# A change to a kernel

A Trainium2 kernel in raw Bass. Each change is traced through the code before it is run; then its result is given, and at the end why.

## The inputs

From the reference program:

~~~python
D_MODEL = 1024
BATCH = 1
SEQ = 256
DEPTH = 1
MIX_WIDTH = D_MODEL
PLE_DIM = 256
DA_WIDTH = MIX_WIDTH // 2
DA_HEADS = 4
DA_V_DIM = DA_WIDTH // DA_HEADS
DA_HEAD_DIM = DA_V_DIM // 2
ROT_DIM = DA_HEAD_DIM // 4
ROPE_THETA = 500000.0
Q_BLOCK = 128
HG_WIDTH = MIX_WIDTH - DA_WIDTH
HG_HEADS = 4
HG_KEY_DIM = HG_WIDTH // HG_HEADS
HG_VAL_DIM = HG_WIDTH // HG_HEADS
CHUNK = 64
D_FF = 2816
CONV_WIDTH = 3
EPS = 1e-6
IN_SPLIT_SIZES = (
    DA_HEADS * 2 * DA_HEAD_DIM,
    DA_HEADS * 2 * DA_HEAD_DIM,
    DA_HEADS * DA_V_DIM,
    HG_HEADS * HG_KEY_DIM,
    HG_HEADS * HG_KEY_DIM,
    HG_HEADS * HG_KEY_DIM,
    HG_HEADS * HG_VAL_DIM,
    HG_HEADS * HG_VAL_DIM,
)
IN_COLS = sum(IN_SPLIT_SIZES)
IN_SPLIT_POINTS = tuple(int(c) for c in np.cumsum(IN_SPLIT_SIZES)[:-1])
HEAD_DIM = 64
FOX_HEADS = 8
DSA_HEADS = 8
IDX_HEADS = 8
IDX_DIM = 32
TOPK_MAX = 256
ROPE_FRACTION = 4
N_SUBLAYERS = 3
NORM_EPS = 1e-6
FOX_WIDTH = FOX_HEADS * HEAD_DIM
def setup_inputs(seed=0):
    out = dict(first_inputs(seed))
    for name, value in second_inputs(seed + 1).items():
        if name != "x":
            out[name + "_2"] = value
    return out
def setup_inputs(seed=0):
    import zlib
    import numpy as np
    out = dict(_drawn_inputs(seed))
    spreads = {}
    factors = {'lam_q1': 8.0,
     'lam_k2': 2.871,
     'hg_lb_gamma': 3.599,
     'hg_norm_g': 2.838,
     'ffn_conv_b': 5.91,
     'norm_ple_g': 7.328,
     'ada_b_2': 3.561,
     'norm_g_2': 4.03,
     'fox_f_bias_2': 64.0,
     'fox_qk_g_2': 8.0,
     'dsa_qk_g_2': 8.0}
    for name, (base, spread) in spreads.items():
        noise = np.random.default_rng([zlib.crc32(name.encode()), seed]).standard_normal(out[name].shape)
        drawn = base * np.exp(spread * noise) if base else spread * noise
        out[name] = jnp.asarray(drawn.astype(out[name].dtype))
    for name, factor in factors.items():
        out[name] = (out[name] * factor).astype(out[name].dtype)
    return out
~~~

## The kernel

This version passes the check below. Parts that the changes do not touch are left out, as marked.

~~~python
from contextlib import ExitStack
import numpy as np
import concourse.bass as bass
from concourse import mybir
ALU = mybir.AluOpType
ACT = mybir.ActivationFunctionType
F32 = mybir.dt.float32
F32R = mybir.dt.float32r
I32 = mybir.dt.int32
BF16 = mybir.dt.bfloat16
AXX = mybir.AxisListType.X
P = 128
S = 256
TT = S // P
D = 1024
KT = D // P
FF = 2816
FSTEP = FF // 256
ADA_UNITS = FSTEP
ADA_TAIL = (9 * D - 256 * FSTEP - 512 * FSTEP) // 256
MOD_AT = [0, 2 * FSTEP, 6 * FSTEP, 9 * KT]
# ... lines 22 to 49 left out
          ("final", 8), ("subln", 1), ("hgnorm", 1)]
ROWS_B = [("ada_b", 72), ("norm_g", 24), ("c", 8), ("gamma", 16), ("foxg", 2), ("dsag", 2)]
def offsets(rows):
    at, out = 0, {}
    for name, n in rows:
        out[name] = at
        at += n
    return out, at
COL_A, NROW_A = offsets(ROWS_A)
COL_B, NROW_B = offsets(ROWS_B)
# ... lines 60 to 66 stand in the diff
    p = np.arange(P)
    def part(name):
        at = CONST_AT[name]
        return out[:, at:at + dict(CONST)[name]]
    part("ident")[p, p] = 1.0
    for name, period, half in (("rotA", 64, 8), ("rotI", 32, 4)):
        for m in range(P):
            if m % period < half:
                part(name)[m + half, m] = -1.0
            elif m % period < 2 * half:
                part(name)[m - half, m] = 1.0
    part("mean64")[:, :] = (p[:, None] // 64 == p[None, :] // 64) / 64.0
    part("causal")[:, P:] = np.where(p[None, :] <= p[:, None], 0.0, BIG)
    part("admit")[:, P:] = np.where(p[None, :] // 64 <= p[:, None] // 64, 0.0, BIG)
    for n, b in enumerate(LEVELS[1:]):
        same = p[:, None] // b == p[None, :] // b
        halves = p[:, None] // (b // 2) != p[None, :] // (b // 2)
# ... lines 84 to 89 stand in the diff
        if m % 64 < 16:
            part("freq")[m, 0] = f_a[m % 8]
        if m % 32 < 8:
            part("freq")[m, 1] = f_i[m % 4]
    return out
def two_blocks(nc, A, out):
    with ExitStack() as ctx:
        def sb(name, shape, dt=F32):
            return ctx.enter_context(nc.sbuf_tensor(name, [P] + shape, dt))
        def ps(name, shape):
            return ctx.enter_context(nc.psum_tensor(name, [P] + shape, F32))
        sems = {}
        def sem(name):
            if name not in sems:
                sems[name] = ctx.enter_context(nc.semaphore(name))
            return sems[name]
# ... lines 106 to 108 left out
        adacc = sb("adacc", [512])
# ... lines 110 to 125 left out
        ones = sb("ones", [P])
# ... lines 127 to 134 left out
        def region(start=0):
            at = [start]
            def take(*shape):
                n = int(np.prod(shape))
                v = scr[:, at[0]:at[0] + n]
                at[0] += n
                assert at[0] <= SCR, at[0]
                if len(shape) == 2:
                    return v.rearrange("p (a b) -> p a b", b=shape[1])
                if len(shape) == 3:
                    return v.rearrange("p (a b c) -> p a b c", b=shape[1], c=shape[2])
                if len(shape) == 4:
                    return v.rearrange("p (a b c d) -> p a b c d", b=shape[1], c=shape[2], d=shape[3])
                return v
            return take
        psA = ps("psA", [4, 512])
        psX = ps("psX", [4, 512])
# ... lines 152 to 154 left out
        psS = psX[:, 3, :]
        accv = psA[:, :, :].rearrange("p a (b c) -> p (a b) c", b=2)
        def acc(o):
            return psA[:, o % 4, S * (o // 4):S * (o // 4) + S]
        def cst(name, n=None):
            at = CONST_AT[name]
            return con[:, at:at + (n or dict(CONST)[name])]
        ident = cst("ident")
        rotA, rotI, mean64 = cst("rotA"), cst("rotI"), cst("mean64")
# ... lines 164 to 179 left out
        take = region()
        xtok = take(TT, D)
        ptok = take(TT, S)
        rowsA, rowsB = take(P), take(P)
        take = region((6 * 4 + 8 + 8) * S)
        posi = take(3, S)
        ang, kr, red = take(3, S), take(3, S), take(3, S)
        lamr = take(4, 64)
        lamp = take(2, 64)
        take = region()
        qT, kT = take(4, S), take(4, S)
        dvt, hvt = take(TT, 512), take(TT, 512)
        hqT, gT = take(4, S), take(4, S)
        lf = take(8, S)
        kin = nb
        E = take(8, TT, 129)
        qk = [take(2, 1024) for _ in range(2)]
# ... lines 197 to 204 left out
        rot1 = adacc[:, :]
        hn_sq = at_qk[0].rearrange("p (h s) -> p h s", h=8)[:, 0:4]
        hn_rt = at_qk[0].rearrange("p (h s) -> p h s", h=8)[:, 4:8]
        hn_of = at_qk[1].rearrange("p (h s) -> p h s", h=8)[:, 0:4]
        take = region()
        f_t, f_g, f_a = take(2, S), take(2, S), take(2, S)
        f_s = take(2, 512)
        adar = [take(2048) for _ in range(2)]
        nb2 = take(KT, S)
        gsq = take(KT, P)
# ... lines 215 to 220 stand in the diff
        fvt = take(TT, 512)
        dkT, ikT, iqT = take(S), take(S), take(2, S)
        dvt2, iwt = take(TT, 64), take(TT, 8)
        gaS, gbS = take(KT, S), take(KT, S)
        Fc = take(S)
        m_sq, m_rt, m_xn = take(512), take(512), take(512)
        m_p = [take(384) for _ in range(3)]
        m_w = [take(384) for _ in range(2)]
        lgs = [m_w[0][:, 0:S], m_w[1][:, 0:S], m_p[0][:, 0:S]]
        m_d = [take(2, P) for _ in range(2)]
        m_s = take(160)
        sc0, sc1 = take(P), take(S)
        top8 = take(8)
# ... lines 234 to 239 left out
        def chunk_src(w, c0, cols=256):
            return w.rearrange("(k p) n -> p k n", p=P)[:, :, c0:c0 + cols]
# ... lines 242 to 244 left out
        def _(sp):
            def load(b, srcs, i=0):
                if b >= RING:
                    sp.wait_ge(sem("lo_ready"), b - 2 + 3 * i)
                for n, (dst, src) in enumerate(srcs):
                    sp.dma_start(dst, src).then_inc(sem(f"raw{b % 3}"), 16)
            def cols(b, w, c0):
                return [(kview(raw[b % 3], KT), chunk_src(w, c0))]
            def rows2(b, w, r0):
                rows = slice(r0, r0 + 256) if isinstance(r0, int) else bass.ds(r0, 256)
                return [(kview(raw[b % 3], 2), w[rows, :].rearrange("(k p) n -> p k n", p=P))]
            def coldyn(b, w, c0):
                if isinstance(c0, int):
                    return cols(b, w, c0)
                return [(kview(raw[b % 3], KT), w.rearrange("(k p) n -> p k n", p=P)[:, :, bass.ds(c0, 256)])]
# ... lines 260 to 275 left out
            for table, at, dst in ((ROWS_A, COL_A, rowsA), (ROWS_B, COL_B, rowsB)):
                for name, cnt in table:
                    if name in rows:
                        sp.dma_start(dst[at[name]:at[name] + cnt, :], rows[name]).then_inc(small_load, 16)
# ... lines 280 to 292 left out
            for j in range(2, 16):
                what, c0 = IN1_COLS[j]
                if what in ("hv", "dv"):
                    half, c0 = j % 2, c0 - 256 * (j % 2)
                    load(j, [(kview(raw[j % 3], 4), A["w_in"][0].rearrange("(k p) n -> p k n", p=P)[:, 4 * half:4 * half + 4, c0:c0 + 512])])
                else:
                    load(j, cols(j, A["w_in"][0], c0))
# ... lines 300 to 302 left out
            def ada(u, tile, r=0, cols=256, k0=0, ks=KT):
                if not (isinstance(u, int) and u == 0):
                    sp.wait_ge(sem(f"ada{r}_used"), u)
                c0 = P * tile
                c = slice(c0, c0 + cols) if isinstance(c0, int) else bass.ds(c0, cols)
                sp.dma_start(kview(adar[r], ks), adaw[:, k0:k0 + ks, c]).then_inc(sem(f"ada{r}_loaded"), 16)
            def ada_unit(u):
                ada(u, 2 * u)
            def ada_group(g, r):
                ada(g if r else g + ADA_UNITS, MOD_AT[1] + 4 * g, r, 512, 4 * r, 4)
            def ada_tail(v):
                ada(2 * FSTEP + v, MOD_AT[2] + 2 * v)
            def ffn(b, w1, w3, w2, piece, peel):
# ... lines 316 to 332 left out
                with sp.Fori(peel, FSTEP - 2) as i:
                    step(i, peel == 1)
                step(FSTEP - 2, peel == 1)
                load(b + 32, rows2(b + 32, w2, 256 * (FSTEP - 1)))
# ... lines 337 to 339 left out
            def group(i, n):
# ... lines 341 to 347 left out
            for j in range(4):
                load(PGATE + j, cols(PGATE + j, A["w_ple_gate"][0], 256 * j))
                if j == 0:
                    ada_unit(FSTEP - 1)
            ada_group(0, 0)
            ada_group(0, 1)
            ffn(FFN2, *(A[f"ffn1_{w}_2"][0] for w in ("w1", "w3", "w2")), group, 1)
            wi = A["w_in_2"][0]
            for j, (what, c0) in enumerate(IN2_COLS):
                n = IN2 + j
                if what == "misc":
                    load(n, [(kview(raw[n % 3], KT)[:, :, at:at + w], chunk_src(wi, c, w)) for at, c, w in MISC[c0]])
                else:
                    load(n, cols(n, wi, c0))
                if j < 2:
                    ada_group(FSTEP - 1, j)
# ... lines 364 to 368 left out
            ffn(FFN3, *(A[f"ffn2_{w}_2"][0] for w in ("w1", "w3", "w2")), tail, ADA_TAIL)
# ... lines 370 to 380 left out
        def _(act):
            a_ = nc.scalar
            def hi(b, i=0):
                if isinstance(i, int) and b + 3 * i >= CHUNKS:
# ... lines 385 to 389 left out
            def squares(m, ks, need):
                for k in ks:
# ... lines 392 to 395 left out
            def norm(m, need, shift, meanwhile=None, first=0):
# ... lines 397 to 401 left out
                act.wait_ge(sem("mean_ready"), m + 1)
                if m == 3:
                    a_.activation(rootv[:, :], psW[:, 2, 0:S], ACT.Ln, bias=eps2).then_inc(sem("ln_done"), 1)
                else:
                    a_.activation(rootv[:, :], psS[:, 0:S], ACT.Ln, bias=eps).then_inc(sem("ln_done"), 1)
                act.wait_ge(sem("ln_done"), m + 1)
# ... lines 408 to 412 left out
                if m == 3:
                    act.wait_ge(sem("mean1_ready"), 1)
                    a_.activation(rootv[:, :], psS[:, 0:S], ACT.Ln, bias=eps).then_inc(sem("final_ln"), 1)
# ... lines 416 to 421 left out
            act.wait_ge(sem("small_set"), 1)
# ... lines 423 to 446 left out
            for j, (what, c0) in enumerate(IN1_COLS[:BESIDE1]):
# ... lines 448 to 557 left out
            def ffn(b, f, before_last=None):
                def gate(i):
                    if f == 0:
                        act.wait_ge(sem("conv_ready"), i + 1)
                    else:
                        act.wait_ge(sem("wt_used"), b + 3 * i + (1 if isinstance(i, int) and i == 0 else 0))
                    a_.activation(f_g, f_t if f == 0 else psW[:, 0, :].rearrange("p (a s) -> p a s", a=2),
                                  ACT.Gelu if f == 0 else ACT.Silu).then_inc(sem("ge_ready"), 1)
                def hidden_hi(i, q=0):
                    act.wait_ge(sem("actf_ready"), FSTEP * f + i + 1)
                    a_.copy(oh[:, q:q + 2, :], f_a).then_inc(sem("fhi_ready"), 1)
                def step(i):
                    hi(b + 5, i)
                    act.wait_ge(sem("actf_ready"), FSTEP * f + i + 1)
                    gate(i + 1)
                    if isinstance(i, int):
# ... lines 574 to 582 left out
                if f:
                    act.wait_ge(sem("actf_ready"), FSTEP * f)
# ... lines 585 to 588 left out
                with act.Fori(0, FSTEP - 2) as i:
                    step(i)
                step(FSTEP - 2)
# ... lines 592 to 616 left out
            def head_rms(n):
# ... lines 618 to 622 left out
                a_.activation(m_rt[:, 0:w], psS[:, 0:w], ACT.Ln, bias=eps).then_inc(sem("m_ln"), 1)
                act.wait_ge(sem("m_ln"), n + 1)
                a_.activation(m_rt[:, 0:w], m_rt[:, 0:w], ACT.Exp, scale=-0.5).then_inc(sem("m_root"), 1)
            def evict(j):
                what, c0 = IN2_COLS[j]
# ... lines 628 to 644 left out
                elif what == "fv":
                    a_.copy(fvt[:, :, c0 - 1024:c0 - 768], two).then_inc(sem("in2_read_act"), 1)
# ... lines 647 to 649 left out
            for j in range(FOX):
# ... lines 651 to 654 left out
                if j == 3:
                    act.wait_ge(sem("mc_tr"), 1)
                    tok = psS[:, 0:S].rearrange("p (t c) -> p t c", t=2)
# ... lines 658 to 678 left out
            def heads_out(tag, base):
                for c in range(2):
                    act.wait_ge(sem(f"{tag}_pv"), 4 * c + 4)
                    dst = slice(4 * base + 2 * c, 4 * base + 2 * c + 2)
                    a_.copy(oh[:, dst, :], psA[:, 2 + c, :].rearrange("p (a s) -> p a s", a=2)).then_inc(sem(f"{tag}_ohi"), 1)
# ... lines 684 to 738 left out
        def _(dve):
            v_ = nc.vector
            chain = [0, 0, 0]
            def link(ins):
                chain[0] += 1
                ins.then_inc(sem("dve_link"), 1)
                dve.wait_ge(sem("dve_link"), chain[0] + chain[1] * chain[2])
            def lo(b, i=0):
                if isinstance(i, int) and b + 3 * i >= CHUNKS:
                    return
                dve.wait_ge(sem("hi_ready"), b + 1 + 3 * i)
# ... lines 750 to 756 stand in the diff
                                             colB("norm_g", 8 * s, 8), ALU.add, ALU.mult))
            def norm(m, gain, shift):
                dve.wait_ge(sem("root_ready"), m + 1)
                def low(k):
                    dve.wait_ge(sem("hhi_ready"), KT * m + k + 1)
                    v_.scalar_tensor_tensor(hl[:, k, :], nb[:, k, :], shift(k), hh[:, k, :].bitcast(F32),
                                            ALU.add, ALU.subtract).then_inc(sem("hlo_ready"), 1)
                for k in range(KT):
                    v_.scalar_tensor_tensor(nb[:, k, :], xT[:, k, :], gain(k), rstd[:, :],
                                            ALU.mult, ALU.mult).then_inc(sem("hs_ready"), 1)
# ... lines 767 to 770 left out
            v_.memset(ones[:, :], 1.0)
# ... lines 772 to 777 left out
            v_.memset(eps, EPS).then_inc(sem("small_set"), 1)
            dve.wait_ge(sem("cols_tr"), 1)
            v_.tensor_copy(colsA[:, :], psS[:, 0:NROW_A])
            v_.tensor_copy(colsB[:, :], psS[:, P:P + NROW_B]).then_inc(sem("cols_ready"), 1)
# ... lines 782 to 794 left out
            link(v_.tensor_tensor(mx, ge[:, :, 0, :], ge[:, :, 1, :], ALU.add))
# ... lines 796 to 798 left out
            v_.tensor_scalar(omlb, lb, -1.0, 1.0, ALU.mult, ALU.add).then_inc(sem("lb_ready"), 1)
# ... lines 800 to 805 left out
            def angles(part):
                magic = 12582912.0
                c1 = 6.28125
                c2 = float(np.float32(int((2 * np.pi - c1) * 2 ** 18) / 2 ** 18))
                c3 = float(np.float32(2 * np.pi - c1 - c2))
                if part == 0:
                    dve.wait_ge(sem("pos_loaded"), 128)
                    dve.wait_ge(sem("con_loaded"), 16)
                    freq = cst("freq")
                    v_.tensor_scalar(negid[:, :], ident, -1.0, None, ALU.mult)
                    link(v_.tensor_copy(ang, posi.bitcast(I32)))
                    v_.tensor_scalar(ang[:, 0:2, :], ang[:, 0:2, :], freq[:, 0:1], None, ALU.mult)
                    link(v_.tensor_scalar(ang[:, 2, :], ang[:, 2, :], freq[:, 1:2], None, ALU.mult))
                elif part == 1:
                    link(v_.tensor_scalar(kr, ang, float(1 / (2 * np.pi)), magic, ALU.mult, ALU.add))
                    link(v_.tensor_scalar(kr, kr, -magic, None, ALU.add))
                elif part == 2:
                    link(v_.scalar_tensor_tensor(red, kr, -c1, ang, ALU.mult, ALU.add))
                    link(v_.scalar_tensor_tensor(red, kr, -c2, red, ALU.mult, ALU.add))
                else:
                    link(v_.scalar_tensor_tensor(red, kr, -c3, red, ALU.mult, ALU.add))
# ... lines 827 to 835 left out
            def diffs(n):
# ... lines 837 to 847 left out
                B = LEVELS[n - 1]
# ... lines 849 to 865 left out
            def place(n):
                dve.wait_ge(sem("lev_mm"), n + 1)
                dve.wait_ge(sem("lev_placed"), n)
                for t in range(TT):
                    src = psA[:, 2 * (n % 2) + t, :].rearrange("p (h s) -> p h s", h=4)
                    m = cst("levels")[:, (n - 2) * P:(n - 1) * P] if n <= 7 else ident
# ... lines 872 to 874 left out
            nlev = len(LEVELS) + 2
# ... lines 876 to 881 left out
            def rotary(dst, src, rot, table, width, tmp):
# ... lines 883 to 887 left out
                link(v_.tensor_tensor(dst, src, c, ALU.mult))
                return v_.tensor_tensor(dst, dst, tmp, ALU.add)
# ... lines 890 to 896 left out
            for j, (what, c0) in enumerate(IN1_COLS[:BESIDE1]):
# ... lines 898 to 911 left out
                if j == 3:
                    v_.memset(E[:, :, :, 0:1], 0.0)
                    for d in range(4):
                        dve.wait_ge(sem("lf_ready"), d + 1)
                        for t in range(TT):
                            v_.tensor_tensor_scan(E[:, d, t, 1:129], ones[:, :], lf[:, d, P * t:P * t + P], 0.0, ALU.mult, ALU.add)
                if j == 4:
                    dve.wait_ge(sem("in1_read_act"), 4)
                    dve.wait_ge(sem("ksum_ready"), 1)
                    for h in range(4):
                        ins = v_.scalar_tensor_tensor(ksum[:, h, :], kin[:, 4 + h, :], omlb[:, 4 + h:5 + h], ksum[:, h, :],
                                                      ALU.mult, ALU.add)
                    ins.then_inc(sem("ksum_ready"), 1)
                    for i in range(2):
                        v_.tensor_tensor_reduce(lamp[:, i, :], lamr[:, 2 * i, :], lamr[:, 2 * i + 1, :], 1.0, 0.0,
                                                ALU.mult, ALU.add, lamt[:, i:i + 1]).then_inc(sem("lam_ready"), 1)
                    for d in range(4, 8):
                        dve.wait_ge(sem("lf_ready"), d + 1)
                        for t in range(TT):
                            ins = v_.tensor_tensor_scan(E[:, d, t, 1:129], ones[:, :], lf[:, d, P * t:P * t + P], 0.0,
                                                        ALU.mult, ALU.add)
                    link(ins)
                if j == 5:
# ... lines 935 to 937 left out
                    link(v_.tensor_tensor(kb, Eb[:, :, :, 0:128], kb, ALU.add))
                    diffs(0)
                if j == 6:
                    dve.wait_ge(sem("lam_exp"), 1)
                    v_.scalar_tensor_tensor(nlam, lamt[:, 3:4], -LAMBDA_INIT, lamt[:, 2:3], ALU.add,
# ... lines 943 to 947 left out
            def da_max(n):
                dve.wait_ge(sem("da_sc"), n + 1)
                sc = psX[:, 2 + n % 2, :].rearrange("p (m k) -> p m k", m=2)
                v_.tensor_reduce(da_s[:, 2 * n:2 * n + 2], sc, AXX, ALU.max, negate=True).then_inc(sem("da_max"), 1)
# ... lines 952 to 1003 left out
            for j in range(4):
                if j:
                    lo(OUT1 + j + 2)
                if j < 3:
                    dve.wait_ge(sem("wt_used"), OUT1 + j + 1)
                    x = xT[:, 2 * j:2 * j + 2, :]
                    v_.tensor_tensor(x, x, psW[:, j % 3, :].rearrange("p (a s) -> p a s", a=2), ALU.add).then_inc(sem("x_ready"), 1)
            dve.wait_ge(sem("out1_half"), 1)
            v_.tensor_tensor(xT[:, 6, :], xT[:, 6, :], psW[:, 0, 0:S], ALU.add).then_inc(sem("x_ready"), 1)
            dve.wait_ge(sem("wt_used"), OUT1 + 4)
            v_.tensor_tensor(xT[:, 7, :], xT[:, 7, :], psW[:, 1, 0:S], ALU.add).then_inc(sem("x_ready"), 1)
            gatep = psW[:, 0, :].rearrange("p (a s) -> p a s", a=2)
            upp = psW[:, 1, :].rearrange("p (a s) -> p a s", a=2)
            def conv(f, nb_, i, first):
                dve.wait_ge(sem("wt_used"), nb_ + 1 + 3 * i)
                if first:
                    dve.wait_ge(sem("ge_ready"), FSTEP * f + i + first)
                for t in range(2):
                    def tap(j):
                        if isinstance(i, int):
                            return colsA[:, 22 * j + 2 * (i + first) + t:22 * j + 2 * (i + first) + t + 1]
                        return colsA[:, bass.ds(2 * i + (22 * j + 2 * first + t), 1)]
                    ft = f_t[:, t, :]
                    link(v_.tensor_scalar(ft, gatep[:, t, :], tap(1), tap(3), ALU.mult, ALU.add))
                    link(v_.scalar_tensor_tensor(ft[:, 1:S], gatep[:, t, 0:S - 1], tap(0), ft[:, 1:S], ALU.mult, ALU.add))
                    ins = v_.scalar_tensor_tensor(ft[:, 0:S - 1], gatep[:, t, 1:S], tap(2), ft[:, 0:S - 1], ALU.mult, ALU.add)
                ins.then_inc(sem("conv_ready"), 1)
            def ada_piece(u, r=0, ks=KT, group=None):
                dve.wait_ge(sem(f"ada{r}_loaded"), 16 * (group if r else u) + 16)
                if r:
# ... lines 1034 to 1041 stand in the diff
                    if r == 0 and k == 0:
                        ins = v_.tensor_scalar(acc, w[:, k, :], c, None, ALU.mult)
                    else:
                        ins = v_.scalar_tensor_tensor(acc, w[:, k, :], c, acc, ALU.mult, ALU.add)
# ... lines 1046 to 1051 stand in the diff
                if f > 0 or first:
                    dve.wait_ge(sem("flo_ready"), FSTEP * f + i + first)
                v_.tensor_tensor(f_a, f_g, upp, ALU.mult).then_inc(sem("actf_ready"), 1)
            def hidden_lo(f, i, first, q=0):
                dve.wait_ge(sem("fhi_ready"), FSTEP * f + 1 + i + first)
                dve.wait_ge(sem("actf_ready"), FSTEP * f + 1 + i + first)
                v_.tensor_tensor(ol[:, q:q + 2, :], f_a, oh[:, q:q + 2, :].bitcast(F32), ALU.subtract).then_inc(sem("flo_ready"), 1)
            def piece(f, i, part):
                if f == 0 and part:
                    ada_piece(i + 1)
                if f == 1:
                    ada_piece(i + 1 + FSTEP, part, 4, i + 1)
                if f == 2 and part and isinstance(i, int) and i + 1 < ADA_TAIL:
                    ada_piece(i + 1 + 2 * FSTEP)
            def step(f, b, i):
                last = isinstance(i, int) and i == FSTEP - 2
                if f == 0:
                    conv(f, b + 2, i, 1)
                lo(b + 5, i)
                piece(f, i, 0)
                hidden(f, b + 3, i, 1)
                if last:
                    hidden_lo(f, i, 1, 2)
                    piece(f, i, 1)
                lo(b + 6, i)
                if not last:
                    piece(f, i, 1)
# ... lines 1079 to 1085 stand in the diff
                dve.wait_ge(sem("gate_rows_set"), 2)
                dve.wait_ge(sem("x_rows_set"), 2)
                for g in range(4):
                    half = slice(512 * (g % 2), 512 * (g % 2) + 512)
                    dve.wait_ge(sem("rows_done"), g + 1)
                    link(v_.tensor_tensor(part_sum[:, g, :], psA[:, g, :], grow[:, half], ALU.mult))
                    y = xrow[:, g // 2, half]
                    v_.tensor_tensor(y, y, part_sum[:, g, :], ALU.add).then_inc(sem("out_ready"), 1)
            def ffn(b, f, gate):
                lo(b + 2)
                if f == 0:
                    conv(f, b, 0, 0)
                piece(f, -1, 0)
                lo(b + 3)
                hidden(f, b + 1, 0, 0)
                piece(f, -1, 1)
                lo(b + 4)
                hidden_lo(f, 0, 0)
# ... lines 1104 to 1110 stand in the diff
                    step(f, b, i)
                assert chain[0] - start == links, (chain[0] - start, links)
                chain[0], chain[1], chain[2] = start + links * (FSTEP - 2), 0, 0
                if f == 2:
                    half_gate(f)
                    for k in range(KT):
                        v_.tensor_scalar(gdiag[:, k // 4, P * (k % 4):P * (k % 4) + P], ident, modT[:, 64 + k:65 + k], None,
                                         ALU.mult).then_inc(sem("gate_diag"), 1)
                step(f, b, FSTEP - 2)
                if f == 1:
# ... lines 1121 to 1126 left out
                for k in range(KT):
                    if k < KT - 1:
                        dve.wait_ge(sem("acc_done"), (KT - 1) * f + k + 1)
                    else:
                        dve.wait_ge(sem("wt_used"), b + 33)
                    if gate is None:
                        ins = v_.tensor_tensor(xT[:, k, :], xT[:, k, :], acc(k), ALU.add)
                    else:
                        ins = v_.scalar_tensor_tensor(xT[:, k, :], acc(k), gate(k), xT[:, k, :], ALU.mult, ALU.add)
                    ins.then_inc(sem("x_ready"), 1)
                lo(b + 34)
            norm(1, lambda k: colA("norm_ffn", k), lambda k: zero)
# ... lines 1139 to 1145 stand in the diff
            link(v_.tensor_scalar(gain_s, gain_s, eps, 1.0 / D, ALU.add, ALU.mult))
            for k in range(KT):
                v_.tensor_scalar(gsq[:, k, :], ones[:, :], gain_s[:, k:k + 1], None, ALU.mult).then_inc(sem("gsq_ready"), 1)
            for j in range(4):
                lo(PGATE + j + 2)
                dve.wait_ge(sem("pg_sig"), j + 1)
                dve.wait_ge(sem("wt_used"), PLE + 1)
                if j == 3:
                    for t in range(2):
                        dve.wait_ge(sem("pg_sig"), 4 + t)
                        sg = f_s[:, 1, S * t:S * t + S]
                        link(v_.tensor_tensor(sg, sg, accv[:, 6 + t, :], ALU.mult))
                        v_.tensor_tensor(xT[:, 6 + t, :], xT[:, 6 + t, :], sg, ALU.add).then_inc(sem("x_ready"), 1)
# ... lines 1159 to 1162 left out
                v_.tensor_tensor(xT[:, v, :], xT[:, v, :], sg, ALU.add).then_inc(sem("x_ready"), 1)
# ... lines 1164 to 1170 left out
            def normed(n):
# ... lines 1172 to 1175 left out
                if what == "dq":
                    dst = dqT[:, 2 * n - 10:2 * n - 8, :].rearrange("p a s -> p (a s)")
                    src = dst
                else:
                    dst = dkT if what == "misc" else {"fq": fqT, "fk": fkT}[what][:, 2 * (n // 3):2 * (n // 3) + 2, :].rearrange("p a s -> p (a s)")
                    src = psW[:, NORM_AT[n] % 3, 0:w]
                v_.scalar_tensor_tensor(dst, src, gain, m_rt[:, 0:w], ALU.mult, ALU.mult).then_inc(sem("in2_read_dve"), 1)
            for j in range(FOX):
# ... lines 1184 to 1193 left out
                if j == 3:
                    dve.wait_ge(sem("in2_read_act"), 1)
                    v_.tensor_scalar(lgs[0][0:8, :], mcT[0:8, :], ffb, None, ALU.add).then_inc(sem("ff_x"), 1)
                if j == 5:
# ... lines 1198 to 1201 left out
                    link(v_.tensor_tensor_scan(Fc[0:8, :], one[0:8, :].broadcast_to([8, S]), lgs[2][0:8, :], 0.0, ALU.mult, ALU.add))
# ... lines 1203 to 1205 left out
                    for t in range(4):
                        ins = v_.tensor_scalar(Fb[:, t, :], Fone, cst("sel")[:, t:t + 1], None, ALU.mult)
                    ins.then_inc(sem("F_ready"), 1)
            def rotate_pairs(n):
# ... lines 1210 to 1214 left out
                r = psS[:, 0:512].rearrange("p (a s) -> p a s", a=2) if two else psS[:, 0:S]
                rotary(x, x, r, table, 2 if two else 1,
                       m_xn.rearrange("p (a s) -> p a s", a=2) if two else m_xn[:, 0:S]).then_inc(sem("rot2_done"), 1)
            def head_max(tag, h, bias0, bias1):
# ... lines 1219 to 1222 left out
                for qt in range(2):
# ... lines 1224 to 1226 left out
                    link(v_.tensor_tensor_reduce(v, s, b, 1.0, -3e38, ALU.add, ALU.max, m_s[:, c:c + 1]))
# ... lines 1228 to 1236 left out
            def out_lo(tag, base):
                for c in range(2):
                    dve.wait_ge(sem(f"{tag}_ohi"), c + 1)
                    dst = slice(4 * base + 2 * c, 4 * base + 2 * c + 2)
                    v_.tensor_tensor(ol[:, dst, :], psA[:, 2 + c, :].rearrange("p (a s) -> p a s", a=2),
                                     oh[:, dst, :].bitcast(F32), ALU.subtract).then_inc(sem(f"{tag}_olo"), 1)
            causal = cst("causal")
# ... lines 1244 to 1259 left out
            for qt in range(2):
# ... lines 1261 to 1263 left out
                for h in range(8):
# ... lines 1265 to 1267 left out
                    else:
                        ins = v_.scalar_tensor_tensor(sc, r, iwt[:, qt, h:h + 1], sc, ALU.mult, ALU.add)
# ... lines 1270 to 1274 left out
                link(v_.tensor_tensor(d, d, cst("admit")[:, P:2 * P], ALU.add))
# ... lines 1276 to 1290 left out
            for c in range(2):
# ... lines 1292 to 1294 left out
                for t in range(2):
# ... lines 1296 to 1305 left out
                    v_.tensor_tensor(mg, ga, gb, ALU.add).then_inc(sem("mg_ready"), 1)
# ... lines 1307 to 1310 left out
            for j in range(4):
# ... lines 1312 to 1316 left out
                for t in range(2):
# ... lines 1318 to 1321 left out
                    v_.scalar_tensor_tensor(xT[:, k, :], y, modT[:, 40 + k:41 + k],
                                            xT[:, k, :], ALU.mult, ALU.add).then_inc(sem("x_ready"), 1)
# ... lines 1324 to 1326 left out
        def _(pe):
            def have(b, i=0):
                pe.wait_ge(sem("lo_ready"), b + 1 + 3 * i)
            def mm3(dst, ws, w, xh, xl, start, stop):
                wh, wl = (w(kview(b, ws[1])) for b in (whi[ws[0] % 3], wlo[ws[0] % 3]))
                pe.matmul(dst, wh, xh, start=start, stop=False, skip_group_check=True)
                pe.matmul(dst, wh, xl, start=False, stop=False, skip_group_check=True)
                return pe.matmul(dst, wl, xh, start=False, stop=stop, skip_group_check=True)
            def mm3t(dst, ws, w, xh, xl, start, stop):
                wh, wl = (w(kview(b, ws[1])) for b in (whi[ws[0] % 3], wlo[ws[0] % 3]))
                pe.matmul(dst, xh, wh, start=start, stop=False, skip_group_check=True)
                pe.matmul(dst, xh, wl, start=False, stop=False, skip_group_check=True)
                return pe.matmul(dst, xl, wh, start=False, stop=stop, skip_group_check=True)
# ... lines 1340 to 1351 left out
            def gemm_pair(b, banks, m, warm=0):
                for _w in range(warm):
                    pe.matmul(psW[:, 2, :], zeros[:, :], zeros[:, 0:1].broadcast_to([P, 512]), start=True, stop=True, skip_group_check=True)
                for n in range(2):
                    have(b + n)
                    wh, wl = (kview(x, KT) for x in (whi[(b + n) % 3], wlo[(b + n) % 3]))
                    for k in range(KT):
                        if n == 0:
                            pe.wait_ge(sem("hhi_ready"), KT * m + k + 1)
                        for t in range(2):
                            dst = banks[n][:, 256 * t:256 * t + 256]
                            pe.matmul(dst, wh[:, k, P * t:P * t + P], hh[:, k, :], start=(k == 0 and t == 0), stop=False, skip_group_check=True)
                            pe.matmul(dst, wl[:, k, P * t:P * t + P], hh[:, k, :], start=False, stop=False, skip_group_check=True)
                for n in range(2):
                    wh = kview(whi[(b + n) % 3], KT)
                    for k in range(KT):
                        if n == 0:
                            pe.wait_ge(sem("hlo_ready"), KT * m + k + 1)
                        for t in range(2):
                            ins = pe.matmul(banks[n][:, 256 * t:256 * t + 256], wh[:, k, P * t:P * t + P], hl[:, k, :],
                                            start=False, stop=(k == KT - 1), skip_group_check=True)
# ... lines 1373 to 1380 left out
            def gemm_half(b, dst, t):
                if t == 0:
                    have(b)
                for k in range(KT):
                    ins = mm3(dst, (b, KT), lambda w: w[:, k, P * t:P * t + P], hh[:, k, :], hl[:, k, :], k == 0, k == KT - 1)
# ... lines 1386 to 1401 left out
            def mean(m, k):
                pe.wait_ge(sem("sq_ready"), KT * m + k + 1)
                ins = pe.matmul(psS[:, 0:S], ones1k[:, :], nb[:, k, :], start=(k == 0), stop=(k == KT - 1),
                                skip_group_check=True)
                if k == KT - 1:
                    ins.then_inc(sem("mean_ready"), 1)
# ... lines 1408 to 1417 left out
            pe.transpose(psS[:, 0:NROW_A], rowsA[0:NROW_A, :], ident[0:NROW_A, 0:NROW_A])
            pe.transpose(psS[:, P:P + NROW_B], rowsB[0:NROW_B, :], ident[0:NROW_B, 0:NROW_B]).then_inc(sem("cols_tr"), 1)
            pe.wait_ge(sem("cols_ready"), 1)
            pe.wait_ge(sem("small_set"), 1)
# ... lines 1422 to 1427 left out
            nlev = len(LEVELS) + 2
            def level(n):
# ... lines 1430 to 1433 left out
                for t in range(TT):
                    for h in range(4):
# ... lines 1436 to 1440 left out
                        ins = pe.matmul(psA[:, 2 * (n % 2) + t, P * h:P * h + P], k[:, h, P * t:P * t + P], q[:, h, P * tq:P * tq + P],
                                        start=True, stop=True, skip_group_check=True)
# ... lines 1443 to 1449 left out
            def scores(n, m):
# ... lines 1451 to 1456 left out
                pe.matmul(psX[:, 2 + n % 2, 256 * m:256 * m + 256], qT[r, h, P * qt:P * qt + P], kT[r, h, :],
                          start=(m == 0), stop=True, skip_group_check=True).then_inc(sem("da_sc" if m else "da_sc0"), 1)
# ... lines 1459 to 1477 left out
            def hg_out(half):
                for h in (2 * half, 2 * half + 1):
                    for t in range(TT):
                        ins = pe.matmul(psA[:, 2 + half, 256 * (h % 2):256 * (h % 2) + 256], hvt[:, t, P * h:P * h + P],
                                        AT[:, t, h, :], start=(t == 0 and h % 2 == 0), stop=(t == 1), skip_group_check=True)
# ... lines 1483 to 1488 left out
            def da_pt(n):
# ... lines 1490 to 1492 left out
                for kt in range(2):
                    for m in range(2):
                        ins = pe.matmul(psA[:, n % 2, P * kt:P * kt + P], da_p[n % 3][:, m, P * kt:P * kt + P],
                                        da_d[n % 3][:, m, :], start=(kt == 0 and m == 0), stop=(m == 1), skip_group_check=True)
                ins.then_inc(sem("da_pt"), 1)
            def da_pv(h):
                pe.wait_ge(sem("da_wt"), 2 * h + 2)
                pe.wait_ge(sem("hg_of"), h // 2 + 1)
                for kt in range(2):
                    ins = pe.matmul(psA[:, 2 + h // 2, 256 * (h % 2):256 * (h % 2) + 256], dvt[:, kt, P * h:P * h + P],
                                    da_w[h % 2][:, kt, :], start=(kt == 0 and h % 2 == 0), stop=(kt == 1), skip_group_check=True)
                ins.then_inc(sem("da_oh"), 1)
            def out_piece(j, t, ks, start, stop):
                have(OUT1 + j)
                for k in ks:
                    ins = mm3(psW[:, j, 256 * t:256 * t + 256], (OUT1 + j, KT), lambda w: w[:, k, P * t:P * t + P],
                              oh[:, k, :], ol[:, k, :], start and t == 0 and k == ks[0], stop and k == ks[-1])
# ... lines 1510 to 1566 left out
                            ol[:, q + k, P * t:P * t + P], False, stop)
            def down(b, i, f, first):
                have(b, i)
                pe.wait_ge(sem("flo_ready"), FSTEP * f + i + first)
                if f == 2:
                    for g in range(4):
                        for k in range(2):
                            ins = row_products(b, g, k, 0, False)
                    ins.then_inc(sem("wt_used"), 1)
                    return
                for o in range(KT):
# ... lines 1578 to 1595 stand in the diff
                pe.wait_ge(sem(acc_free[0]), acc_free[1])
                for a in range(4):
                    pe.matmul(psA[:, a, :], zeros[:, :], zeros[:, 0:1].broadcast_to([P, 512]), start=True, stop=False, skip_group_check=True)
                if f < 2:
                    gemm_pair(b, [psW[:, 0, :], psW[:, 1, :]], m, 0)
                if f == 1:
                    pe.wait_ge(sem("final_ready"), 1)
# ... lines 1603 to 1618 stand in the diff
                    pe.wait_ge(sem("gate_diag"), KT)
                    for half in range(2):
                        pe.matmul(psX[:, 2 + half, :], ones[:, :], gdiag[:, half, :], start=True, stop=True).then_inc(sem("gate_rows"), 1)
                step(FSTEP - 2)
                have(b + 32)
                pe.wait_ge(sem("flo_ready"), FSTEP * (f + 1))
                if f == 2:
                    for g in range(4):
                        for k in range(2):
                            ins = row_products(b + 32, g, k, 2, k == 1)
                        ins.then_inc(sem("rows_done"), 1)
                    return
                for o in range(KT):
                    if o >= 4:
                        pe.wait_ge(sem("x_ready"), X_DOWN[f] + o - 3)
                    for k in range(2):
# ... lines 1635 to 1642 stand in the diff
                    for k in range(KT - 3, KT):
                        mean(2 * f + 2, k)
            means(1)
            ffn(FFN1, 0, 1, ("da_of", 2))
            pe.wait_ge(sem("x_ready"), X_FFN1 + KT)
            have(PLE)
            for o in range(KT):
                for k in range(2):
# ... lines 1651 to 1656 stand in the diff
            pe.wait_ge(sem("pg_sig"), 3)
            pe.wait_ge(sem("gsq_ready"), KT)
            for k in range(KT):
                pe.wait_ge(sem("sq_ready"), KT * 3 + k + 1)
                ins = pe.matmul(psW[:, 2, 0:S], gsq[:, k, :], nb2[:, k, :], start=(k == 0), stop=(k == KT - 1), skip_group_check=True)
            ins.then_inc(sem("mean_ready"), 1)
            for k in range(KT):
                ins = pe.matmul(psS[:, 0:S], ones1k[:, :], nb2[:, k, :], start=(k == 0), stop=(k == KT - 1), skip_group_check=True)
            ins.then_inc(sem("mean1_ready"), 1)
            ffn(FFN2, 1, 3, ("x_ready", X_PGATE + 5))
            def head_mean(n):
# ... lines 1668 to 1673 left out
                pe.matmul(psS[:, 0:w], mean64, m_sq[:, 0:w], start=True, stop=True).then_inc(sem("m_mean"), 1)
# ... lines 1675 to 1681 left out
            for j in range(2, FOX):
                what, c0 = IN2_COLS[j]
# ... lines 1684 to 1687 left out
                elif (what, c0) == ("misc", 1):
# ... lines 1689 to 1693 left out
                if j == 3:
                    pe.wait_ge(sem("in2_read_act"), 1)
                    pe.wait_ge(sem("m_root"), 2)
                    for t in range(TT):
                        ins = pe.transpose(psS[:, P * t:P * t + P], mcT[:, P * t:P * t + P], ident)
                    ins.then_inc(sem("mc_tr"), 1)
            def rotate_pairs(n):
# ... lines 1701 to 1710 left out
                pe.matmul(psS[:, 0:512 if n >= 2 else S], rot, x, start=True, stop=True).then_inc(sem("rot2"), 1)
# ... lines 1712 to 1715 left out
            def head_pt(tag, h):
# ... lines 1717 to 1722 left out
                pe.matmul(bank[:, 0:128], p[:, 0:128], d[:, 0, :], start=True, stop=True, skip_group_check=True)
                pe.matmul(bank[:, 128:256], p[:, 128:256], d[:, 1, :], start=False, stop=True, skip_group_check=True)
                pe.matmul(bank[:, 256:384], p[:, 256:384], d[:, 1, :], start=False, stop=True, skip_group_check=True).then_inc(sem(f"{tag}_pt"), 1)
            def head_pv(tag, v_of, h):
# ... lines 1727 to 1730 left out
                dst = psA[rows, 2 + t // 2, 256 * (t % 2):256 * (t % 2) + 256]
                pe.matmul(dst, v_of(h, 0), w[:, 0:256], start=(t % 2 == 0), stop=False, skip_group_check=True)
                pe.matmul(dst[:, P:2 * P], v_of(h, 1), w[:, 256:384], start=False, stop=True,
                          skip_group_check=True).then_inc(sem(f"{tag}_pv"), 1)
            def fox_score(h, bank):
                r = slice(64 * (h % 2), 64 * (h % 2) + 64)
                for qt in range(2):
                    w = P * (qt + 1)
                    dst = bank[:, P * qt:P * qt + w]
                    q = slice(P * qt, P * qt + P)
                    pe.matmul(dst, fqT[r, h // 2, q], fkT[r, h // 2, 0:w], start=(qt == 0), stop=False, skip_group_check=True)
                    ins = pe.matmul(dst, Fc[r, q], Fb[r, h // 2, 0:w], start=False, stop=True, skip_group_check=True)
# ... lines 1743 to 1767 left out
            def dots(qt):
# ... lines 1769 to 1771 left out
                for h in range(8):
                    t = h % 4
                    r = slice(32 * t, 32 * t + 32)
                    ins = pe.matmul(psA[:, t, (h // 4) * w:(h // 4) * w + w], iqT[r, h // 4, P * qt:P * qt + P], ikT[r, 0:w],
                                    start=(h < 4), stop=True, skip_group_check=True, tile_position=(32 * t, 0))
                ins.then_inc(sem("ix_dots"), 1)
            def dsa_score(h, bank):
                r = slice(64 * (h % 2), 64 * (h % 2) + 64)
                for qt in range(2):
                    w = P * (qt + 1)
                    ins = pe.matmul(bank[:, P * qt:P * qt + w], dqT[r, h // 2, P * qt:P * qt + P], dkT[r, 0:w],
                                    start=(qt == 0), stop=True, skip_group_check=True)
# ... lines 1784 to 1850 left out
~~~

## The check

Each version is built for the chip and then run in the instruction-level simulator with its race detector on. The run must end, and the outputs must be finite and agree with the reference within bounds. A version can fail by a data race, a semaphore race, a deadlock, NaN or inf, wrong values, a read of memory that it has not written, or a refusal by the build. The simulator fills memory that was never written with NaN and refuses most reads of bytes that still belong to an earlier tile.

## Change 1, to the kernel above

~~~diff
--- before.py
+++ after.py
@@ -60,7 +60,7 @@
 ROT_BANK = [3, 3, 3, 3]
 LEVELS = [128, 64, 32, 16, 8, 4, 2]
 CONST = [("ident", 128), ("rotA", 128), ("rotI", 128), ("mean64", 128), ("causal", 256),
-         ("admit", 256), ("levels", 128 * (len(LEVELS) - 1)), ("freq", 2), ("sel", 4)]
+         ("admit", 256), ("levels", 128 * (len(LEVELS) - 1)), ("freq", 2), ("sel", 4), ("fold", 32)]
 CONST_AT, CONST_N = offsets(CONST)
 def constants():
     out = np.zeros((P, CONST_N), np.float32)
@@ -84,6 +84,7 @@
         part("levels")[:, n * P:(n + 1) * P] = same & halves
     for t in range(4):
         part("sel")[:, t] = p % 32 == 2 * t + p // 64
+    part("fold")[p, p % 32] = 1.0
     f_a = np.float32(THETA) ** (-np.arange(8, dtype=np.float32) / np.float32(8))
     f_i = np.float32(THETA) ** (-np.arange(0, 8, 2, dtype=np.float32) / np.float32(8))
     for m in range(P):
@@ -215,6 +216,7 @@
         xrow = nb2.rearrange("p k s -> p (k s)").rearrange("p (t d) -> p t d", t=TT)
         grow = gsq.rearrange("p k s -> p (k s)")
         gdiag = f_s
+        ada_t, ada_parts = take(512), take(4 * 72)
         part_sum = adar[0].rearrange("p (a b) -> p a b", a=4)
         take = region()
         fqT, fkT, dqT = take(4, S), take(4, S), take(4, S)
@@ -750,7 +752,7 @@
                 v_.tensor_tensor(wlo[b % 3][:, :], raw[b % 3][:, :], whi[b % 3][:, :].bitcast(F32),
                                  ALU.subtract).then_inc(sem("lo_ready"), 1)
             def modulation(pieces, c0, c1):
-                dve.wait_ge(sem("ada_sum"), pieces)
+                dve.wait_ge(sem("ada_fold"), pieces)
                 link(v_.tensor_tensor(modT[:, c0:c1], psS[:, 256 + c0:256 + c1], colB("ada_b", c0, c1 - c0), ALU.add))
             def gains(s):
                 link(v_.scalar_tensor_tensor(gain2[:, 8 * s:8 * s + 8], modT[:, 24 * s + 8:24 * s + 16], 1.0,
@@ -1034,8 +1036,6 @@
                     dve.wait_ge(sem("ada0_used"), u + 1)
                 elif isinstance(u, int) and u == 0:
                     dve.wait_ge(sem("cond_ready"), 1)
-                else:
-                    dve.wait_ge(sem("ada_sum"), u)
                 w, acc = kview(adar[r], ks), adacc[:, 0:2048 // ks]
                 for k in range(ks):
                     c = condT[:, 4 * r + k:4 * r + k + 1]
@@ -1046,6 +1046,13 @@
                     if k < ks - 1:
                         link(ins)
                 ins.then_inc(sem(f"ada{r}_used"), 1)
+                if r or ks == KT:
+                    n = 2048 // ks
+                    dve.wait_ge(sem(f"ada{r}_used"), (group if r else u) + 1)
+                    link(v_.transpose(ada_t[:, 0:n], acc))
+                    c0 = 88 + 16 * group if r else 8 * u + (88 if isinstance(u, int) and u >= 2 * FSTEP else 0)
+                    dst = ada_parts[:, c0:c0 + n // 32] if isinstance(c0, int) else ada_parts[:, bass.ds(c0, n // 32)]
+                    v_.tensor_reduce(dst, ada_t[:, 0:n].rearrange("p (b k) -> p b k", k=32), AXX, ALU.add).then_inc(sem("ada_part"), 1)
             def hidden(f, nb_, i, first):
                 dve.wait_ge(sem("wt_used"), nb_ + 1 + 3 * i)
                 dve.wait_ge(sem("ge_ready"), FSTEP * f + 1 + i + first)
@@ -1079,7 +1086,7 @@
                     lo(b + 7, i)
                     hidden_lo(f, i, 1)
             def half_gate(f):
-                modulation((f + 1) * FSTEP if f == 1 else 2 * FSTEP + ADA_TAIL, MOD_AT[f], MOD_AT[f + 1])
+                modulation(f + 1, MOD_AT[f], MOD_AT[f + 1])
                 g = modT[:, 48 * f - 32:48 * f - 24]
                 link(v_.tensor_scalar(g, g, 0.5, None, ALU.mult))
             def rows_out():
@@ -1104,7 +1111,7 @@
                 peel = ADA_TAIL - 1 if f == 2 else 0
                 for i in range(peel):
                     step(f, b, i)
-                links, start = [11, 6, 0][f], chain[0]
+                links, start = [12, 7, 0][f], chain[0]
                 chain[1] = links
                 with dve.Fori(peel, FSTEP - 2) as i:
                     chain[2] = i
@@ -1139,7 +1146,7 @@
             ffn(FFN1, 0, None)
             norm(2, lambda k: colA("norm_ple", k), lambda k: zero)
             lo(PLE + 2)
-            modulation(FSTEP, MOD_AT[0], MOD_AT[1])
+            modulation(1, MOD_AT[0], MOD_AT[1])
             gains(0)
             link(v_.tensor_tensor(gain_f, gain2[:, 0:8], colA("final", 0, 8), ALU.mult))
             link(v_.tensor_tensor(gain_s, colA("final", 0, 8), colA("final", 0, 8), ALU.mult))
@@ -1578,18 +1585,13 @@
                     for k in range(2):
                         ins = mm3(acc(o), (b, 2), lambda w: w[:, k, P * o:P * o + P], oh[:, k, :], ol[:, k, :], False, False)
                 ins.then_inc(sem("wt_used"), 1)
-            def ada_sums(f, i):
-                if f == 1:
-                    pe.wait_ge(sem("ada1_used"), i + 1)
-                else:
-                    pe.wait_ge(sem("ada0_used"), f * FSTEP + i + 1)
-                n = 4 if f == 1 else 2
-                c0 = 256 + n * i + MOD_AT[f]
-                for k in range(n):
-                    dst = psS[:, c0 + k:c0 + k + 1] if isinstance(i, int) else psS[:, bass.ds(c0 + k, 1)]
-                    ins = pe.matmul(dst, adacc[:, P * k:P * k + P], ones[:, 0:1], start=True, stop=True,
-                                    skip_group_check=True)
-                ins.then_inc(sem("ada_sum"), 1)
+            def ada_fold(f):
+                pe.wait_ge(sem("ada_part"), (FSTEP, 2 * FSTEP, 2 * FSTEP + ADA_TAIL)[f])
+                c0, c1 = MOD_AT[f], MOD_AT[f + 1]
+                for q in range(4):
+                    ins = pe.matmul(psS[32 * q:32 * q + 32, 256 + c0:256 + c1], cst("fold"), ada_parts[:, 4 * c0 + q:4 * c1:4],
+                                    start=True, stop=True, skip_group_check=True)
+                ins.then_inc(sem("ada_fold"), 1)
             def ffn(b, f, m, acc_free):
                 if f == 2:
                     gemm_pair(b, [psW[:, 0, :], psW[:, 1, :]], m, 0)
@@ -1603,16 +1605,14 @@
                 def step(i):
                     pe.wait_ge(sem("ge_ready" if f else "conv_ready"), FSTEP * f + i + 1)
                     gemm(b + 2, psW[:, 0, :], hh, hl, i)
-                    if f == 1:
-                        ada_sums(f, i)
                     pe.wait_ge(sem("actf_ready"), FSTEP * f + i + 1)
                     gemm(b + 3, psW[:, 1, :], hh, hl, i)
-                    if f == 0 or (f == 2 and isinstance(i, int) and i < ADA_TAIL):
-                        ada_sums(f, i)
                     down(b + 4, i, f, 1)
                 peel = ADA_TAIL if f == 2 else 0
                 for i in range(peel):
                     step(i)
+                if f == 2:
+                    ada_fold(f)
                 with pe.Fori(peel, FSTEP - 2) as i:
                     step(i)
                 if f == 2:
@@ -1635,8 +1635,8 @@
                         ins = mm3(acc(o), (b + 32, 2), lambda w: w[:, k, P * o:P * o + P], oh[:, 2 + k, :], ol[:, 2 + k, :],
                                   False, k == 1)
                     ins.then_inc(sem("acc_done" if o < KT - 1 else "wt_used"), 1)
-                    if o == 1 and f < 2:
-                        ada_sums(f, FSTEP - 1)
+                    if o == 1 and f == 1:
+                        ada_fold(f)
                     if o >= 3 and f < 2:
                         mean(2 * f + 2, o - 3)
                 if f < 2:
@@ -1651,6 +1651,7 @@
                     ins = mm3(accv[:, o, :], (PLE, 2), lambda w: w[:, k, P * o:P * o + P], pTh[:, k, :], pTl[:, k, :],
                               o % 2 == 0 and k == 0, k == 1)
             ins.then_inc(sem("wt_used"), 1)
+            ada_fold(0)
             gemm_pair(PGATE, [psW[:, 0, :], psW[:, 1, :]], 2)
             gemm(PGATE + 2, psW[:, 2, :], hh, hl)
             gemm_halves(PGATE + 3, psW[:, 0:2, 0:S], hh, hl, "pg_half", lambda t: pe.wait_ge(sem("pg_sig"), 1 + t))
~~~

### Trace

1. Hunks, in order.
- `CONST` gains `("fold", 32)`, and `constants()` fills it as `[p, p % 32] = 1`.
- The FFN scratch region gains `ada_t` (512) and `ada_parts` (288).
- `modulation` waits on `ada_fold` instead of `ada_sum`.
- `ada_piece` loses the `ada_sum` wait. It gains an `ada{r}_used` wait, a linked transpose, and a reduce into `ada_parts` that increments `ada_part`.
- `half_gate` and the first `modulation` use counts 1, 2, 3. `links` becomes `[12, 7, 0]`.
- On PE, `ada_sums` becomes `ada_fold(f)`: four matmuls into psS, 32 partitions each. Calls: f=2 after the peel, f=1 at `o == 1`, f=0 after the PLE matmuls.

2. Is the arithmetic the same? The DVE transpose works on separate 32×32 blocks, so `ada_t[32Q+a, 32b+k] = acc[32Q+k, 32b+a]`. The reduce over k gives `ada_parts[32Q+a, b]`. The fold sums the four Q onto output row a. Block b belongs to tile b//4, quarter b%4, so output partition 32q+a with columns `4*c0+q : 4*c1 : 4` is the right one. Counts are 22, 44 and 6. The sum matches the old matmul by ones.

3. Columns of `ada_parts`. `MOD_AT` is [0, 22, 66, 72] and `ADA_TAIL` = (9216-2816-5632)/256 = 3.
- f=0: u=0 writes 0..7, u=5 writes 40..47, u=10 writes 80..87.
- f=1: group 0 writes 88..103, group 10 writes 248..263.
- f=2: u=22 gives 176+88 = 264..271, u=24 gives 280..287.
All 288 columns are written before their fold reads them. In f=1 the r=0 half has ks=4 and skips the transpose, as it should.

4. Link counts. f=0: two t with two conv links each make 4, seven from the piece, one new: 12. f=1: 3+3+1 = 7. f=2: the dynamic body has no piece, so 0. The builder's assert holds.

5. Removed wait: can the next piece overwrite `adacc` while it is still read? The only reader is now the transpose, and `link` makes DVE wait for its completion. The last accumulate is waited on through `ada{r}_used` (u+1, or group+1) before the transpose. `ada_t` is rewritten only after the links of the following piece, each issued behind the old reduce on the strict FIFO. These close.

6. Scratch: 1536 + 1024 + 4096 + 2048 + 1024 = 9728, plus 800 is 10528. The block-1 region reaches 8192 + 2064 + 4096 = 14352 under the same assert, so there is room. The new tiles overlay the tail of `E` and the head of `qk`, dead once DVE passed `wt_used >= OUT1 + 4`. The later `m_sq` and `m_rt` (9616..10640) overlay `ada_parts`; they are written in the second input projection, behind the means that follow fold(1) on PE.

7. Semaphore totals and deadlock. Fold(0) needs `ada_part` 11, reached at DVE step i=9. Fold(1) needs 22, reached by group 10 in the last step. Fold(2) needs 25: DVE makes u=22 in the prologue, 23 in step 0, 24 in step 1, and PE folds after step 2. None of those DVE pieces waits for a fold. `modulation` waits for 1, 2, 3, one per call. No cycle.

8. Operand rules. The output starts at 0/32/64/96, all column tiles by the Trainium skill's tensor engine page, and the output is fp32 PSUM. Whether the builder wants an explicit `tile_position` at 96 is not printed; no finding.

9. Now psS, which is psX bank 3. Could `start=True` break an open sum? Mean(2) closes with k=7 before the PLE block, and fold(1) runs at o=1, before mean(4) starts at o=3. No sum is cut.

10. Which other engine uses psS around fold(0)? ACT in norm(2): `act.wait_ge(sem("mean_ready"), m + 1)` and then `a_.activation(rootv[:, :], psS[:, 0:S], ACT.Ln, bias=eps)`, signalled by `ln_done`. PE raises `mean_ready` to 3 at the end of ffn(FFN1), then runs:
- `pe.wait_ge(sem("x_ready"), X_FFN1 + KT)`: increments DVE makes before norm(2), before the Ln.
- `have(PLE)`: `lo_ready` at PLE+1. In ffn, `lo(b + 6, 9)` is b+33 and `lo(b + 34)` ends it; then comes `lo(PLE + 2)`, so PLE is b+33. Its low part is made in the last step, before the Ln.
- 48 matmuls into psA, none waiting on ACT.
- `ada_fold(0)`: waits only for `ada_part` >= 11, also before the Ln.

11. So is the fold after the Ln? No wait in that chain comes from `ln_done`, `root_ready` or `hhi_ready`; the first such wait is inside `gemm_pair(PGATE, ..., 2)`, one line after the fold. The Ln reads columns 0..255 and the fold writes 256..277 of the same bank in all four quadrants. The bytes differ, but the Trainium skill's PSUM page says a TensorE write and a ScalarE read on one bank × quadrant collide even at disjoint columns, and asks for semaphores by bank. The 48 matmuls only make the overlap unlikely in time; they order nothing.

12. Did the old placement have this hole? Old sums for f=0 ran inside the steps, after norm 1's `hhi_ready` waits, and at `o == 1`, ahead of the means that feed the Ln. They were ordered on both sides. The kernel keeps banks apart elsewhere too: acc(4) shares only the bank of acc(0), yet waits for `x_ready`.

13. The other folds. Fold(1) comes after `final_ready` and before mean(4). Fold(2) follows gemms that needed hh of its norm, and the gate rows in that bank wait for `gate_diag`, made after `half_gate`. Both are ordered.

14. Forecast: arithmetic, columns, links and counts hold. The fault met first should be the unordered pair on psX bank 3, PE's `ada_fold(0)` against ACT's Ln of norm(2). It rests on the detector judging by order and bank rather than by bytes or time.

Verdict before the run: it fails with a data race (chance of passing: 35 in 100).

### Result

The version failed with a data race.

~~~text
PsumBankConflict: PSUM bank conflict (core 0): PE WRITE(psX) and the earlier Activation READ(psX) both use PSUM bank 7, partitions 0-31, and nothing orders them: the earlier instruction is Activation instruction #218 and engine PE is only synchronized with Activation instructions through #217.
Prior Instruction I-805 : ACT Activation wait:S[mean_ready]>=3 out=[dt.float32@rootv_set:[[256, 128], [1, 256]]] in=[dt.float32@psX_set+1536:[[2048, 128], [1, 256]], dt.float32@small_set:[[64, 128], [1, 1]], 1, 0] func=ActivationFunctionType.Ln  update:S[ln_done]++1
Current Instruction I-4874 :  PE Matmult wait:S[ada_part]>=11 out=[dt.float32@psX_set+1792:[[2048, 32], [1, 22]]] in=[dt.float32@scr_set+10240:[[14400, 128], [4, 22]], dt.float32@con_set+1798:[[1830, 128], [1, 32]]] start_tensor_calc=True stop_tensor_calc=True tile_size=(128, 32) tile_position=(0, 0) 
~~~

## Trying a fix

Steps 10 and 11 found it: Activation #218 is norm 2's Ln reading psX bank 3 (PSUM bank 7), and PE I-4874, waiting only for ada_part>=11, is fold 0's first matmul. PE must wait for that Ln's ln_done, count 3, before the fold.

~~~diff
--- before.py
+++ after.py
@@ -1652,4 +1652,5 @@
                               o % 2 == 0 and k == 0, k == 1)
             ins.then_inc(sem("wt_used"), 1)
+            pe.wait_ge(sem("ln_done"), 3)
             ada_fold(0)
             gemm_pair(PGATE, [psW[:, 0, :], psW[:, 1, :]], 2)
~~~

Norms 0, 1 and 2 raise ln_done to 3, and the third increment comes from the conflicting Ln, so all four matmuls follow its read. That Ln needs only mean_ready at 3, already raised, and the next gemm_pair depends on it anyway, so no deadlock is expected. The build accepted the column tiles. A later conflict around folds 1 and 2 or the scratch overlay could still have been hidden. Chance of passing: 85 in 100.

The patched version passed the check.

The pass confirms that the wait on `ln_done` at 3 orders the fold behind the Ln, and that no second fault was hidden from the simulator; the patched version was not run on a chip. The patch cures the fault and keeps the whole change. It gives up only the fold's overlap with that Ln, since the next `gemm_pair` waits behind it anyway.

## Why change 1 failed

The Trainium skill's PSUM page gives the rule: two engines may not use one PSUM bank and quadrant at once, even at disjoint columns. Before the change, the sums for f=0 preceded the means on PE's queue, and the Ln waited for the last mean. On a chip an overlap would be a hardware error and could give the Ln wrong data; the PLE matmuls may separate the two in time but order nothing.

The trace in hindsight. The forecast was right, and steps 10 and 11 decided it. One detail of step 6 is false and harmless: `m_sq` spans 9616..10128 and does not reach `ada_parts` (10240..10528), which lies under `m_rt` alone. Step 10 leaned on left-out lines for the `X_FFN1` value; the message settles this, with PE synchronized only through #217. The result also settles the doubt in step 14, whether the detector judges by bank rather than bytes. The pass of the patched version bears out, in the simulator, the transpose arithmetic, the column map, the link counts 12 and 7, and the missing `tile_position` at partition 96, which step 8 left open.

To carry over. When a PSUM write is moved later on its queue, list every other engine's access to the same bank and quadrant that used to be ordered after the write, and find for each the wait that orders it before or after the new place, whatever the columns.
